# A change to a kernel

A Trainium2 kernel in raw Bass. Each change is traced through the code before it is run; then its result is given, and at the end why.

## The inputs

From the reference program:

~~~python
D_MODEL = 1024
BATCH = 1
SEQ = 512
DEPTH = 2
GRID_W = 64
CTX_LEN = 256
N_MIXERS = 2
RMS_EPS = 1e-6
RW_HEAD = 64
RW_WIDTH = D_MODEL
RW_HEADS = RW_WIDTH // RW_HEAD
W_LORA = 64
A_LORA = 64
RW_IN_COLS = 4 * RW_WIDTH + 2 * (W_LORA + A_LORA)
RW_MIX_COLS = 3 * RW_WIDTH + 2 * (W_LORA + A_LORA)
GN_EPS = 64e-5
DA_HEADS = 8
DA_HEAD = 64
DA_VHEAD = 2 * DA_HEAD
DA_QW = DA_HEADS * 2 * DA_HEAD
DA_VW = DA_HEADS * DA_VHEAD
DA_GW = DA_VW
DA_IN_COLS = 2 * DA_QW + DA_VW + DA_GW
SUBLN_EPS = 1e-5
ROPE_THETA = 10000.0
ROPE_FREQS = DA_HEAD // 4
Q_BLOCK = 128
N_A = (DEPTH + 1) // 2
N_B = DEPTH // 2
HEAD_DIM = 64
N_HEADS_MOBA = 6
N_HEADS_DIL = 6
N_HEADS_MEM = 4
D_MOBA = N_HEADS_MOBA * HEAD_DIM
D_DIL = N_HEADS_DIL * HEAD_DIM
D_MEM = N_HEADS_MEM * HEAD_DIM
D_MIX = D_MOBA + D_DIL + D_MEM
D_IN = 4 * D_MOBA + 4 * D_DIL + 2 * D_MEM
N_MEM = 256
MOBA_BLOCK = 256
MOBA_TOPK = 3
MOBA_Q_CHUNK = 32
DIL_PATTERNS = ((128, 1), (512, 4), (2048, 16))
EPS = 1e-6
def setup_inputs(seed=0):
    out = dict(first_inputs(seed))
    for name, value in second_inputs(seed + 1).items():
        if name != "x":
            out[name + "_2"] = value
    return out
def setup_inputs(seed=0):
    import zlib
    import numpy as np
    out = dict(_drawn_inputs(seed))
    spreads = {}
    factors = {'norm_g': 6.221,
     'rw_w2': 8.0,
     'rw_a0': 7.242,
     'rw_a2': 7.408,
     'rw_gn_g': 45.395,
     'rw_gn_b': 42.481,
     'da_qn': 8.0,
     'da_kn': 8.0,
     'da_lam': 8.0,
     'da_subln': 64.0,
     'mem_2': 2.775,
     'norm_g_2': 8.0,
     'mem_norm_g_2': 25.204,
     'qk_g_2': 8.0}
    for name, (base, spread) in spreads.items():
        noise = np.random.default_rng([zlib.crc32(name.encode()), seed]).standard_normal(out[name].shape)
        drawn = base * np.exp(spread * noise) if base else spread * noise
        out[name] = jnp.asarray(drawn.astype(out[name].dtype))
    for name, factor in factors.items():
        out[name] = (out[name] * factor).astype(out[name].dtype)
    return out
~~~

## The kernel

This version passes the check below. Parts that the changes do not touch are left out, as marked.

~~~python
from collections import Counter, namedtuple
from contextlib import ExitStack
import math
import numpy as np
import concourse.bass as bass
from concourse import mybir
ALU = mybir.AluOpType
ACT = mybir.ActivationFunctionType
F32 = mybir.dt.float32
F32R = mybir.dt.float32r
AX = mybir.AxisListType
NCTX, NLAT, NT = 256, 512, 768
# ... lines 13 to 57 left out
        before, upto = (s < q, s <= q) if d == 0 else (s > q, s >= q)
# ... lines 59 to 85 left out
    mult = (dist <= 128).astype(f) + (dist % 4 == 0) + (dist % 16 == 0)
# ... lines 87 to 122 left out
def run(gen):
    for _ in gen:
        pass
# ... lines 126 to 132 left out
class Place:
    def __init__(self, nc, ctx, T):
        self.nc, self.ctx, self.T = nc, ctx, T
        self.s = Signals(*[ctx.enter_context(nc.semaphore(n)) for n in NAMES])
        self.at = Counter()
        self.top = 0
        self.psum = ctx.enter_context(nc.psum_tensor("ps", [128, 8, 512], F32))
        self.con = self.sb(ctx, "con", [NCON])
        self.par = self.sb(ctx, "par", [NPAR])
        self.sm = self.sb(ctx, "sm", [160])
        self.modc = self.sb(ctx, "modc", [2, 24, 2])
        self.s0 = self.sb(ctx, "s0", [8, 2])
        self.AB = self.sb(ctx, "AB", [2, 8, 2])
        self.pcA = self.sb(ctx, "pcA", [8, 24])
# ... lines 147 to 153 stand in the diff
        end = place + (4 * math.prod(cols) + 31) // 32 * 32
        assert end <= SBUF_BYTES, name
        if at is None:
            c.callback(self.back_to, place)
            self.top = end
        return self.nc.alloc_sbuf_tensor_at(name, [128] + list(cols), dtype, offset=SBUF_BASE + place)
    def back_to(self, place):
        self.top = place
    def C(self, name, a=0, n=None):
        o, w = CCOLS[name]
        return self.con[:, o + a:o + (w if n is None else a + n)]
# ... lines 165 to 167 left out
    def count(self, name, n):
        v = self.at[name]
        self.at[name] += n
        return v
# ... lines 172 to 175 left out
class Weights:
    def __init__(self, K, c, name, plan):
        self.K, self.plan = K, plan
        self.raw = K.sb(c, name, [3, 8, 128])
        self.hi, self.lo = K.sb(c, name + "h", [2, 8, 128], F32R), K.sb(c, name + "l", [2, 8, 128], F32R)
        n = len(plan)
        self.sem = [K.s.w_raw0, K.s.w_raw1, K.s.w_raw2]
        self.raw0 = [K.count(f"w_raw{i}", 16 * len(range(i, n, 3))) for i in range(3)]
        self.hi0, self.lo0 = K.count("w_hi", n), K.count("w_lo", n)
        self.homes = {}
        p, self.first = K.at["prod"], []
        for _, k in plan:
            self.first.append(p)
            p += k
        K.at["prod"] = p
    def prod(self, n, j):
        return self.first[n] + j + 1
# ... lines 193 to 198 left out
    def halves(self, n):
        return self.homes.get(n) or (self.hi[:, n % 2], self.lo[:, n % 2])
    def split_hi(self, e, n):
        if n < len(self.plan):
            e.wait_ge(self.sem[n % 3], self.raw0[n % 3] + 16 * (n // 3 + 1))
            if n >= 2 and n not in self.homes:
                e.wait_ge(self.K.s.prod, self.used(n - 4 if n - 2 in self.homes else n - 2))
            e.activation(self.halves(n)[0], self.raw[:, n % 3], ACT.Copy).then_inc(self.K.s.w_hi, 1)
    def split_lo(self, e, n):
        if n < len(self.plan):
            e.wait_ge(self.K.s.w_hi, self.hi0 + n + 1)
            hi, lo = self.halves(n)
            e.tensor_tensor(lo, self.raw[:, n % 3], hi.bitcast(F32),
                            ALU.subtract).then_inc(self.K.s.w_lo, 1)
def product_pe(K, e, W, n, x, cols, banks, free, ready=None):
    hi, lo = x
# ... lines 215 to 230 left out
def product_part(K, e, W, n, x, k, bank):
    hi, lo = x
# ... lines 233 to 249 left out
def products_pe(K, e, W, x, parts, ready):
    hi, lo = x
# ... lines 252 to 254 left out
        for n, a, b, bank in parts:
# ... lines 256 to 267 left out
class Rstd:
    def __init__(self, K, name, times, sums=True):
        self.K = K
        s = K.s
        self.ss, self.ln, self.exp, self.m, self.p, self.r = (
            (s.ra_ss, s.ra_ln, s.ra_exp, s.ra_m, s.ra_p, s.ra_r) if name == "ra" else
            (s.rb_ss, s.rb_ln, s.rb_exp, s.rb_m, s.rb_p, s.rb_r) if name == "rb" else
            (s.nx_ss, s.nx_ln, s.nx_exp, s.nx_m, s.nx_p, s.nx_r) if name == "nx" else
            (s.nm_ss, s.nm_ln, s.nm_exp, s.nm_m, s.nm_p, s.nm_r))
        self.v0 = K.count(name + "_ln", times)
        self.ss0 = K.count(name + "_ss", times) if sums else 0
    def done(self, i):
        return self.v0 + i + 1
    def pe(self, e, i, m, lhs, sq):
        e.matmul(m, lhs, sq, start=True, stop=True).then_inc(self.ss, 1)
    def act(self, e, i, m, r, eps, n):
        v = self.v0 + i + 1
        self.K.exp_ln(e)
        e.wait_ge(self.ss, self.ss0 + i + 1)
        e.activation(r, m, ACT.Ln, scale=1.0 / n, bias=self.K.eps[eps]).then_inc(self.ln, 1)
        e.wait_ge(self.ln, v)
        e.activation(r, r, ACT.Exp, scale=-0.5).then_inc(self.exp, 1)
# ... lines 290 to 292 left out
    def dve_first(self, e, i, m, M, r, eps, n):
        e.wait_ge(self.exp, self.v0 + i + 1)
        e.scalar_tensor_tensor(out=M, in0=m, scalar=n * eps, in1=r, op0=ALU.add, op1=ALU.mult).then_inc(self.m, 1)
# ... lines 296 to 299 left out
    def pool(self, e, i, M, r):
        v = self.v0 + i + 1
        e.wait_ge(self.exp, v)
        e.wait_ge(self.m, v)
        e.tensor_tensor(M, M, r, ALU.mult).then_inc(self.p, 1)
        e.wait_ge(self.p, 2 * v - 1)
        e.tensor_tensor(M, M, r, ALU.mult).then_inc(self.p, 1)
    def dve_last(self, e, i, M, r):
        e.wait_ge(self.p, 2 * (self.v0 + i + 1))
# ... lines 309 to 315 stand in the diff
        self.sq, self.ss, self.mul, self.hi, self.lo_v, self.lo_p = (
# ... lines 317 to 324 stand in the diff
            self.R = K.sb(c, "R" + tag, [W])
        else:
            self.rows, self.R = like.rows, like.R
        self.cols, self.banks = spans(W), banks
        self.rs = Rstd(K, name, len(self.cols), False)
# ... lines 330 to 333 left out
    def pe_sum(self, e, k):
        e.wait_ge(self.sq, self.sq0 + k + 1)
        for j, (a, b) in enumerate(self.cols):
            m = e.matmul(self.K.psum[:, self.banks[j], 0:b - a], self.K.ones, self.rows[k % self.n][:, a:b],
                         start=k == 0, stop=k == 7)
        m.then_inc(self.ss, 1)
    def sums(self, j):
        a, b = self.cols[j]
        return self.K.psum[:, self.banks[j], 0:b - a], self.R[:, a:b], self.rows[-1][:, a:b]
# ... lines 343 to 349 stand in the diff
    def finished(self, e):
        self.wait_lo(e, 6)
        self.wait_lo(e, 7)
    def low(self, e, k):
# ... lines 354 to 359 stand in the diff
            m, r, _ = self.sums(j)
            self.K.exp_ln(e)
            e.activation(r, m, ACT.Ln, scale=1.0 / 1024, bias=self.K.eps[1e-6]).then_inc(self.rs.ln, 1)
            e.wait_ge(self.rs.ln, self.rs.done(j))
            e.activation(r, r, ACT.Exp, scale=-0.5).then_inc(self.rs.exp, 1)
    def dve_root(self, e):
        for j in range(len(self.cols)):
            m, r, M = self.sums(j)
            self.rs.dve_first(e, j, m, M, r, 1e-6, 1024.0)
            self.rs.dve_rest(e, j, M, r, 1024.0)
# ... lines 370 to 388 left out
    def act_tail(self, e):
# ... lines 390 to 410 left out
    def dve_tail(self, e, before=lambda: None):
        for j in range(len(self.cols)):
            m, r, M = self.sums(j)
# ... lines 414 to 429 left out
    def pool_tail(self, e):
        yield
        for k in range(1, 8, 2):
            self.low(e, k)
            yield
class Modulation:
    def __init__(self, K, layer, ring, mrow):
        self.K, self.layer, self.ring, self.mrow = K, layer, ring, mrow
        self.n = ring.shape[1]
        self.order = [divmod(i, 4) for i in range(24)]
        s = K.s
        self.sem = [s.mod_in0, s.mod_in1, s.mod_in2, s.mod_in3, s.mod_in4, s.mod_in5, s.mod_in6, s.mod_in7][:self.n]
        self.in0 = [K.count(f"mod_in{i}", 16 * (24 // self.n)) for i in range(self.n)]
        self.mm0, self.row0, self.out0 = (K.count("mod_" + w, k) for w, k in (("mm", 24), ("row", 6), ("out", 8)))
# ... lines 444 to 459 left out
        K = self.K
# ... lines 461 to 463 left out
    def dve_end(self, e, rows):
        K, AB = self.K, self.K.AB[:, self.layer]
# ... lines 466 to 470 left out
    def ready(self, e):
        e.wait_ge(self.K.s.mod_out, self.out0 + 8)
class Early(Modulation):
    def __init__(self, K, ring, mrow):
        super().__init__(K, 0, ring, mrow)
        self.tr0 = K.count("mod_tr", 6)
# ... lines 477 to 494 left out
        K = self.K
# ... lines 496 to 502 left out
    def scaled(self, e):
        e.wait_ge(self.K.s.mod_out, self.out0 + 6)
class Tiled(Modulation):
    def __init__(self, K, layer, ring, mrow):
        super().__init__(K, layer, ring, mrow)
# ... lines 508 to 521 left out
        self.K, T = K, K.T
# ... lines 523 to 529 left out
        self.hT = (K.sb(c, "hTh", [8, NT], F32R), K.sb(c, "hTl", [8, NT], F32R))
# ... lines 531 to 533 left out
        self.W = Weights(K, c, "wa", plan)
# ... lines 535 to 537 left out
        A = lambda k, s: K.AB[:, 0, k, s:s + 1]
        B = lambda k, s: K.modc[:, 0, k, s:s + 1]
# ... lines 540 to 542 left out
        self.ss = K.sb(c, "ss", [772])
        kb0, gbuf0, s90 = K.sb(c, "km0", [NT]), K.sb(c, "gbuf0", [2, NT]), K.sb(c, "s90", [9, NT])
        kb1 = K.sb(c, "km1", [NT])
        self.wp, self.er = K.sb(c, "wp", [2, 780]), K.sb(c, "er", [2, 780])
# ... lines 547 to 549 left out
        self.rs = Rstd(K, "ra", 16)
# ... lines 551 to 554 left out
        K = self.K
# ... lines 556 to 565 left out
        K, s, i = self.K, self.K.s, m % 2
# ... lines 567 to 589 left out
        K, s, i = self.K, self.K.s, m % 2
        pad, ss = self.pads[i], self.ss
# ... lines 592 to 614 left out
        K, s = self.K, self.K.s
# ... lines 616 to 653 left out
        K, s = self.K, self.K.s
# ... lines 655 to 663 left out
        K, s = self.K, self.K.s
        sq = self.sqb[:, 0, :]
# ... lines 666 to 693 left out
        K, s = self.K, self.K.s
# ... lines 695 to 703 left out
        K, s, S9 = self.K, self.K.s, self.s9[gp % 2]
        sq, rr = self.sqb[:, 0, :], self.sqb[:, 1, :]
# ... lines 706 to 747 left out
        K, s, u = self.K, self.K.s, gp % 2
# ... lines 749 to 754 left out
        K, s, u = self.K, self.K.s, gp % 2
        S9, k = self.s9[u], self.kb[u]
        kk, r = S9[:, 7, :], S9[:, 8, :]
        sq, rr, bonus = (self.sqb[:, z, :] for z in range(3))
# ... lines 759 to 817 left out
        K, s = self.K, self.K.s
# ... lines 819 to 842 left out
        K, s, u = self.K, self.K.s, gp % 2
# ... lines 844 to 847 left out
        K, s = self.K, self.K.s
# ... lines 849 to 874 left out
        K, s, S9 = self.K, self.K.s, self.s9[1]
        sq, rr = self.sqb[:, 0, :], self.sqb[:, 1, :]
# ... lines 877 to 910 left out
        K, s, S9, k = self.K, self.K.s, self.s9[1], self.kb[1]
        kk, r = S9[:, 7, :], S9[:, 8, :]
        sq, rr, bonus = (self.sqb[:, z, :] for z in range(3))
# ... lines 914 to 975 left out
        K, s = self.K, self.K.s
# ... lines 977 to 998 left out
        K = self.K
# ... lines 1000 to 1009 left out
    def pe(self, e, fill):
        K, s = self.K, self.K.s
        e.wait_ge(s.cs_silu, 1)
        e.wait_ge(s.con, 16)
        for i in range(16):
            self.mod.pe_part(e, i)
            if i < 8:
                self.norm.pe_sum(e, i)
            if i % 4 == 0 and i:
                self.mod.pe_turn(e, i // 4 - 1)
        self.mod.pe_turn(e, 3)
        self.pe_first(e)
        for c in (4, 5):
            self.mod.pe_turn(e, c)
        self.together(lambda gp: self.pe_project(e, gp), lambda gp: self.pe_post(e, gp),
                      self.pe_last(e), fill)
    def act(self, e, fill):
        K, s = self.K, self.K.s
# ... lines 1028 to 1053 left out
        K, s = self.K, self.K.s
# ... lines 1055 to 1099 left out
class Scan:
    def __init__(self, K, c, mix):
        self.K = K
# ... lines 1103 to 1105 left out
        K.sb(c, "room", [FRONT - (K.top - K.base) // 4])
        pair = lambda name, cols: [K.sb(c, f"{name}{i}", cols) for i in range(2)]
# ... lines 1108 to 1120 left out
        self.S = K.sb(c, "S", [2, 4, 64])
# ... lines 1122 to 1128 left out
        self.rs = Rstd(K, "ra", 16, False)
# ... lines 1130 to 1134 left out
        self.use, self.pp_use, self.ro_use, self.turn_use = [], {}, {}, {}
# ... lines 1136 to 1174 left out
        K, s, w, g, i = self.K, self.K.s, u % 2, u // 6, 6 - 2 * (u % 4)
# ... lines 1176 to 1199 left out
        K, s, ps, w = self.K, self.K.s, self.K.psum, u % 3
        i = self.pp_use[u]
        A, R = self.arrays(u)
# ... lines 1203 to 1249 left out
        s, ps, w, i = self.K.s, self.K.psum, u % 3, self.pp_use[u]
        both = ps[:, 0:2, :].rearrange("x k n -> x (k n)")
# ... lines 1252 to 1270 left out
        s, ps, w, i = self.K.s, self.K.psum, u % 3, self.pp_use[u]
# ... lines 1272 to 1323 left out
    def iv_at(self, u, a=None, v=None, mm=None):
        M, A, V = self.iv[u % 2]
# ... lines 1326 to 1331 left out
        K, ps = self.K, self.K.psum
# ... lines 1333 to 1350 left out
        ps = self.K.psum
# ... lines 1352 to 1367 left out
        K, s, ps, w = self.K, self.K.s, self.K.psum, u % 3
# ... lines 1369 to 1440 left out
        s, ps = self.K.s, self.K.psum
        x, (mm, a, v) = 2 + 2 * (u % 2), self.iv[u % 2]
        banks = ps[:, x:x + 2, :]
# ... lines 1444 to 1478 left out
        s, ps, w = self.K.s, self.K.psum, u % 3
        x, (mm, a, v) = 2 + 2 * (u % 2), self.iv[u % 2]
        banks = ps[:, x:x + 2, :]
# ... lines 1482 to 1529 left out
        s, ps = self.K.s, self.K.psum
        S = self.S
# ... lines 1532 to 1554 left out
        s, ps, S = self.K.s, self.K.psum, self.S
# ... lines 1556 to 1572 left out
        lo, hi = sorted(self.tile(u, d) for d in range(2))
# ... lines 1574 to 1590 left out
        K, s = self.K, self.K.s
        o, sq, rr, src, bg = self.buffers(gp)
# ... lines 1593 to 1609 left out
        K, s = self.K, self.K.s
        o, sq, rr, src, bg = self.buffers(gp)
# ... lines 1612 to 1629 left out
        K, s = self.K, self.K.s
        o, sq, rr, src, bg = self.buffers(gp)
# ... lines 1632 to 1647 left out
        K, s = self.K, self.K.s
        o, sq, rr, src, bg = self.buffers(gp)
        done, p = self.rs.done(2 * gp + 1), 6 * gp
# ... lines 1651 to 1709 left out
        K, s = self.K, self.K.s
# ... lines 1711 to 1727 left out
    def pe(self, e, fill, second):
        self.together(fill, second, lambda u: self.pe_prepare(e, u), lambda u: self.pe_invert(e, u),
                      lambda u: self.pe_chain(e, u), lambda gp: self.pe_readout(e, gp))
    def act(self, e, fill, second):
        self.together(fill, second, lambda u: self.act_prepare(e, u), lambda u: self.act_invert(e, u),
                      lambda u: self.none_chain(e, u), lambda gp: self.act_readout(e, gp))
# ... lines 1734 to 1741 left out
class Mid:
    def __init__(self, K, c, W, scan):
        self.K, self.W, self.scan, self.mod = K, W, scan, scan.mod
        self.yT = (K.sb(c, "yTh", [8, NT], F32R), K.sb(c, "yTl", [8, NT], F32R))
        bgl7 = K.sb(c, "bgl7", [2, NT])
        self.yr = [K.sb(c, f"yr{i}", [NT]) for i in range(4)]
        self.x = K.sb(c, "xTb", [8, NT])
        rows = K.top
        self.hT = None
        A = lambda k, s: K.AB[:, 1, k, s:s + 1]
        B = lambda k, s: K.modc[:, 1, k, s:s + 1]
        self.norm = Norm(K, c, "nx", "1", self.x, NT, [(0, 256, 1), (256, 768, 0)], A, B, None, 2, True, (0, 1))
        self.ros, self.bgl = (scan.ros, K.sb(c, "ro7", [3, NT])), (scan.bgl, bgl7)
        self.cols = spans(NT)
        self.ev0 = K.count("evac_v", 16)
# ... lines 1757 to 1764 left out
        K, s, scan = self.K, self.K.s, self.scan
# ... lines 1766 to 1782 left out
        K, s = self.K, self.K.s
# ... lines 1784 to 1813 left out
        K, s, rs = self.K, self.K.s, self.scan.rs
# ... lines 1815 to 1823 left out
        for gp, (o, sq, rr, src, bg), bank in self.pairs():
# ... lines 1825 to 1829 left out
        for gp, (o, sq, rr, src, bg), bank in self.pairs():
# ... lines 1831 to 1837 left out
        for gp, (o, sq, rr, src, bg), bank in self.pairs():
# ... lines 1839 to 1849 left out
        K, s, rs = self.K, self.K.s, self.scan.rs
        for gp, (o, sq, rr, src, bg), bank in self.pairs():
# ... lines 1852 to 1858 left out
        for gp, (o, sq, rr, src, bg), bank in self.pairs():
            for j, (a, b) in enumerate(self.cols):
                rs.dve_first(e, 2 * gp + j, K.psum[:, bank + j, 0:b - a], sq[:, a:b], rr[:, a:b], 64e-5, 64.0)
        for gp, (o, sq, rr, src, bg), bank in self.pairs():
# ... lines 1863 to 1886 left out
    def bank(k, j):
        return 2 + 2 * (k % 3) + j
    def pe_part(self, e, k, q0, q1):
        K, s, W = self.K, self.K.s, self.W
# ... lines 1891 to 1930 left out
class Diff:
    def __init__(self, K, c, W, hT, x2, norm):
# ... lines 1933 to 1940 left out
        self.tm = two("tma", [512])
        self.p = [[K.sb(c, f"p{q}{i}", [NT]) for i in range(3)] for q in range(2)]
        self.st = [K.sb(c, f"st{i}", [8]) for i in range(3)]
# ... lines 1944 to 1954 stand in the diff
            ("nr_sq", 24), ("nr_mul", 8), ("nr_rq", 512), ("nr_rk", 512), ("nr_sin", 16), ("nr_cos", 16), ("nr_sum", 16),
            ("tok_t", 16), ("tok_c", 16), ("sc_mm", 64), ("sm_max", 64), ("sm_neg", 64), ("sm_exp", 64),
# ... lines 1957 to 1960 left out
        for h in range(8):
            E = lambda i: (s.evac_a, self.ea0 + 6 * h + i)
            M = lambda i: (s.ra_m, self.ra.done(3 * h + i))
# ... lines 1964 to 1966 left out
    def take(self, e, i):
        if i >= 3:
            e.wait_ge(*self.use[i - 3])
        return i % 3
    def pe_product(self, e, n, W, i):
        ready = (lambda k: None)
        return product_pe(self.K, e, self.W, n, self.hT, self.cols[W], [q % 3 for q in i],
                          lambda j: self.take(e, i[j]), ready)
    def pe_project(self, e, h):
# ... lines 1976 to 1988 left out
        bank = self.take(e, i + 2)
# ... lines 1990 to 2011 left out
        for j, (a, c) in enumerate(((0, 4), (4, 6))):
            bank = self.take(e, i + 9 + j)
# ... lines 2014 to 2084 left out
        def scaled(buf, R, z, count):
            e.wait_ge(s.ra_r, self.ra.done(3 * h + count))
            e.wait_ge(s.nr_sum, 2 * h + z + 1)
            e.tensor_tensor(buf[:, :], buf[:, :], R[:, :], ALU.mult).then_inc(s.nr_mul, 1)
# ... lines 2089 to 2252 left out
    def act_attend(self, e, h):
        K, s, psum, b = self.K, self.K.s, self.K.psum, h % 2
        def scores(qt):
            z = 4 * h + qt
            st = self.st[z % 3]
            for cc in range(2):
# ... lines 2259 to 2262 left out
                e.activation(self.p[cc][z % 3][:, :], self.scored(h, qt, cc), ACT.Exp,
                             scale=self.rq[b][:, 2 * qt + cc:2 * qt + cc + 1], bias=st[:, cc:cc + 1], accum_out=st[:, 2 + cc:3 + cc]).then_inc(s.sm_exp, 1)
# ... lines 2265 to 2367 left out
    def pool_end(self, e, h):
        s = self.K.s
        e.wait_ge(s.pv_n, h + 1)
        e.wait_ge(s.evac_a, self.ea0 + 6 * h + 6)
        e.tensor_tensor(self.x2[:, h, :], self.x2[:, h, :], self.gb[h % 2][:, :], ALU.mult).then_inc(s.at_y, 1)
    def act_split(self, e, h):
        s = self.K.s
        e.wait_ge(s.prod, self.W.used(39))
# ... lines 2376 to 2383 stand in the diff
        e.wait_ge(s.yt_hi, h + 1)
        e.tensor_tensor(self.hT[1][:, h, 0:512], self.x2[:, h, :], self.hT[0][:, h, 0:512].bitcast(F32),
                        ALU.subtract).then_inc(s.yt_lo, 1)
    def together(self, project, attend, end, split, ahead):
        run(project(0))
        for h in range(7):
# ... lines 2390 to 2396 stand in the diff
            h += 1
        end(7)
# ... lines 2399 to 2408 left out
    def pe(self, e):
        ahead = self.pe_ahead(e)
        self.together(lambda h: self.pe_project(e, h), lambda h: self.pe_attend(e, h, ahead),
                      lambda h: self.pe_end(e, h), lambda h: None, lambda n: None)
        return ahead
    def act(self, e):
        K, s = self.K, self.K.s
        e.wait_ge(s.lam_v, 4)
        K.exp_ln(e)
        e.activation(K.sm[:, 64:66], K.sm[:, 64:66], ACT.Exp).then_inc(s.lam_e, 1)
        self.together(lambda h: self.act_project(e, h), lambda h: self.act_attend(e, h), lambda h: self.act_end(e, h),
                      lambda h: self.act_split(e, h), lambda n: self.act_ahead(e, n))
# ... lines 2421 to 2446 left out
class Second:
    def __init__(self, K, c, W, x2, diff):
# ... lines 2449 to 2453 left out
        self.nx, self.nm = [], []
        with ExitStack() as cl:
            self.mem = [K.sb(cl, "mem0", [8, 256], at=diff.end)]
            for l in range(2):
# ... lines 2458 to 2464 stand in the diff
                                    (7,), self.nm[0] if l else None))
            end = K.top
        self.aT = [K.sb(c, f"aTc{i}", [4, 512]) for i in range(3)]
        assert K.top >= end
        self.yT = half("yT2", 512)
        self.yo, self.vt = K.sb(c, "yo2", [512]), K.sb(c, "vt2", [512])
        self.qb, self.kb, self.vb, self.gb = two("qc", [512]), two("kc", [512]), two("vc", [4, 128]), two("gc", [512])
        sq = K.top
        self.sq, self.R, self.tm = two("sqc", [512]), two("Rc", [512]), two("tmc", [512])
# ... lines 2474 to 2485 stand in the diff
            ("sm_df", 256), ("tr_mm", 128), ("tr_a", 64), ("tr_v", 64), ("pv_mm", 16), ("at_y", 16), ("yt_hi", 16),
            ("yt_lo", 16))}
        self.use, self.use0 = [], []
        s = K.s
        for P in range(16):
            self.use0.append(len(self.use))
            E = lambda i: (s.evac_a, self.ea0 + 4 * P + i)
            M = lambda i: (s.ra_m, self.ra.done(2 * P + i))
# ... lines 2494 to 2501 left out
    def scaled(P):
        return P + 3 * (P // 8) + min(max(P % 8 - 3, 0), 3)
    def block(self, P):
        return 48 + 40 * (P // 8) + 4 * (P % 8)
    def take(self, e, i):
        if i >= 3:
            e.wait_ge(*self.use[i - 3])
        return i % 3
    def pe_product(self, e, n, x, w, i):
        return product_pe(self.K, e, self.W, n, x, [(0, w)], [i % 3], lambda j: self.take(e, i))
    def wide(self, P):
        return 512 if self.kind(P) < 2 else 256
# ... lines 2514 to 2540 stand in the diff
        run(pk)
        pv = self.pe_product(e, n + 2, src, w, i + 3)
# ... lines 2543 to 2549 stand in the diff
        pg = self.pe_product(e, n + 3, self.hT, 512, i + 5)
        next(pg)
        yield
        e.wait_ge(s.evac_a, self.ea0 + 4 * P + 3)
        bank = self.take(e, i + 6)
        for z in range(w // 128):
            m = e.transpose(psum[:, bank, 128 * z:128 * z + 128], self.vt[:, 128 * z:128 * z + 128], K.ident)
# ... lines 2557 to 2562 stand in the diff
        return self.mq[:, :], self.rq[P % 2][:, :], 8
    def act_project(self, e, P):
        K, s, psum, o = self.K, self.K.s, self.K.psum, self.c0
        n, i, b, w, t = self.block(P), self.use0[P], P % 2, self.wide(P), self.kind(P) < 2
        def evac(out, use, z):
            e.wait_ge(s.prod, self.W.prod(n + z, 0))
            e.activation(out, psum[:, use % 3, 0:out.shape[-1]], ACT.Copy).then_inc(s.evac_a, 1)
# ... lines 2570 to 2588 left out
        self.W.split_hi(e, n + 2)
        yield
# ... lines 2591 to 2611 stand in the diff
        return (self.K.s.nr_rk if z else self.K.s.nr_rq), self.c0[w] + 32 * self.turned(P) + 64
    def sp_turn(self, e, P, z):
        s, b = self.K.s, P % 2
        e.wait_ge(s.evac_a, self.ea0 + 4 * P + z + 1)
# ... lines 2616 to 2618 left out
    def dve_project(self, e, P):
        K, s, psum, o = self.K, self.K.s, self.K.psum, self.c0
        i, b, w, t = self.use0[P], P % 2, self.wide(P), self.kind(P) < 2
        q, k, sin = self.qb[b], self.kb[b], self.bc[:, 512:1024]
        def rstd(z, use):
# ... lines 2624 to 2630 stand in the diff
            e.tensor_tensor(self.tm[z][:, :], self.tm[z][:, :], sin, ALU.mult).then_inc(s.nr_sin, 1)
        def scaled(buf, z):
            if t:
                v = self.turned(P) + z + 1
                e.wait_ge(s.nr_sin, o["nr_sin"] + v)
                e.wait_ge(s.nr_cos, o["nr_cos"] + v)
                e.tensor_tensor(buf, buf, self.tm[z][:, :], ALU.add).then_inc(s.nr_sum, 1)
            if z == 0 and self.kind(P) != 1:
                return
            if t:
                e.wait_ge(s.nr_sum, o["nr_sum"] + v)
            e.wait_ge(s.ra_r, self.ra.done(2 * P + z))
            e.tensor_tensor(buf, buf, self.R[z][:, 0:buf.shape[-1]], ALU.mult).then_inc(s.nr_mul, 1)
        yield
# ... lines 2645 to 2650 stand in the diff
            turned(0)
        rstd(1, i + 4)
# ... lines 2653 to 2656 left out
            turned(1)
        scaled(k[:, 0:w], 1)
# ... lines 2659 to 2667 stand in the diff
        def turned(buf, z):
            e.wait_ge(*self.exchanged(P, z))
# ... lines 2670 to 2768 left out
    def act_attend(self, e, P):
        K, s, psum, o, b = self.K, self.K.s, self.K.psum, self.c0, P % 2
        def exponent(z):
# ... lines 2772 to 2777 left out
            e.activation(pp[:, 0:n], pp[:, 0:n] if self.kind(P) < 2 else psum[:, 4 + i % 2, 0:n], ACT.Exp,
                         scale=0.125 if self.kind(P) == 1 else self.rq[b][:, z:z + 1], bias=st[:, 1:2], accum_out=st[:, 2:3]).then_inc(s.sm_exp, 1)
        def finish(z):
            i, (qt, j), n = 8 * P + z, divmod(z, 2), self.keys(P, z)
            if j:
                e.wait_ge(s.tr_mm, o["tr_mm"] + i + 1)
                if P:
                    e.wait_ge(s.pv_mm, o["pv_mm"] + P)
# ... lines 2786 to 2795 stand in the diff
            self.W.split_hi(e, self.block(P) + 9)
        e.wait_ge(s.at_y, o["at_y"] + P + 1)
        if P >= 8:
            e.wait_ge(s.prod, self.W.used(87))
        e.activation(self.yT[0][:, P % 8, :], self.yo[:, :], ACT.Copy).then_inc(s.yt_hi, 1)
    def dve_attend(self, e, P):
        K, s, psum, o = self.K, self.K.s, self.K.psum, self.c0
        kind = self.kind(P)
        def maximum(z):
# ... lines 2805 to 2809 left out
            if kind < 2:
                w0 = (1024 if kind == 0 else 1536) + 384 - 128 * qt
                e.tensor_tensor_reduce(out=pp[:, 0:n], in0=psum[:, 4 + i % 2, 0:n], in1=self.bc[:, w0:w0 + n],
                                       scale=1.0, scalar=-3.0e38, op0=ALU.add, op1=ALU.max,
# ... lines 2814 to 2823 left out
        def scale(z):
# ... lines 2825 to 2840 left out
        e.wait_ge(s.evac_a, self.ea0 + 4 * P + 4)
        if P:
            e.wait_ge(s.yt_lo, o["yt_lo"] + P)
        e.tensor_tensor(self.yo[:, :], psum[:, 6, :], self.gb[P % 2][:, :], ALU.mult).then_inc(s.at_y, 1)
# ... lines 2845 to 2854 stand in the diff
        e.wait_ge(s.yt_hi, o["yt_hi"] + P + 1)
        e.tensor_tensor(self.yT[1][:, P % 8, :], self.yo[:, :], self.yT[0][:, P % 8, :].bitcast(F32),
                        ALU.subtract).then_inc(s.yt_lo, 1)
    def together(self, l, project, attend):
        run(project(8 * l))
        for P in range(8 * l, 8 * l + 7):
# ... lines 2861 to 2867 stand in the diff
        return self.yT, self.c0["yt_lo"] + 8 * l, self.ev0 + 8 * l
    def pe_out(self, e, l, ahead):
        K, s = self.K, self.K.s
        y, lo0, ev = self.from_y(l)
        e.wait_ge(s.tok_c, self.c0["tok_c"] + 8 * l + 8)
        run(ahead)
        e.wait_ge(s.yt_lo, lo0 + 8)
        for k in range(8):
# ... lines 2876 to 2880 left out
            if l < 1 and k:
                self.nx[l + 1].pe_sum(e, k - 1)
# ... lines 2883 to 2898 stand in the diff
                for m in {0: (0, 1, 2), 3: (3, 4, 5), 4: (6, 7)}.get(k, ()):
# ... lines 2900 to 2909 stand in the diff
            tail = self.nm[l + 1].dve_tail(e)
        else:
            tail = iter(())
        for k in range(8):
            if l < 0 and k in (0, 6):
                e.wait_ge(s.x1_in1 if k else s.x1_in0, 32 if k else 96)
            e.wait_ge(s.prod, self.W.prod(80 + 40 * l + k, 0))
            if l < 0:
                e.scalar_tensor_tensor(out=self.x2[:, k, :], in0=K.psum[:, self.out_bank(l, k), :], scalar=K.modc[:, 1, 16 + k, 0:1],
                                       in1=self.x2[:, k, :], op0=ALU.mult, op1=ALU.add).then_inc(s.evac_v, 1)
# ... lines 2920 to 2938 stand in the diff
    def sp(self, e):
        K, s = self.K, self.K.s
        for k in range(8):
            if k in (0, 6):
                e.wait_ge(s.yt_lo, self.diff.c0["yt_lo"] + (8 if k else 6))
# ... lines 2944 to 2957 left out
    def pe(self, e, ahead):
# ... lines 2959 to 2965 stand in the diff
    def act(self, e):
        self.act_out(e, -1)
        for l in range(2):
            self.normed(e, l)
            self.together(l, lambda P: self.act_project(e, P), lambda P: self.act_attend(e, P))
            self.act_out(e, l)
# ... lines 2972 to 2985 left out
def build(nc, T):
    with ExitStack() as ctx:
# ... lines 2988 to 3008 left out
        with ExitStack() as c:
            mid = Mid(K, c, W, scan)
            hT = (K.sb(c, "hT1h", [8, NT], F32R), K.sb(c, "hT1l", [8, NT], F32R))
            mid.norm.hT, low = hT, K.top
        with ExitStack() as c:
            diff = Diff(K, c, W, hT, x2, mid.norm)
            assert K.top <= low - 2 * 24576
        second = Second(K, ctx, W, x2, diff)
        block = ctx.enter_context(nc.Block())
# ... lines 3018 to 3061 left out
def kernel(**inputs):
# ... lines 3063 to 3119 left out
    for k, a in arrays.items():
        a = _np.ascontiguousarray(a)
        feed["in_" + k] = a
        T[k] = nc.dram_tensor("in_" + k, a.shape, _mybir.dt.float32, kind="ExternalInput").ap()
    for k, shape in (("str", (8, 6, 128, 9, 128)), ("bg", (8, 128, 2, 768)),
                     ("y", (128, 8, 768))):
        T[k] = nc.dram_tensor("s_" + k + "_dram", shape, _mybir.dt.float32, kind="Internal").ap()
    T["x1"] = nc.dram_tensor("x1s", (128, 8, 768), _mybir.dt.float32, kind="Internal").ap()
    T["out"] = nc.dram_tensor("out_x", (128, 8, 512), _mybir.dt.float32, kind="ExternalOutput").ap()
# ... lines 3129 to 3132 left out
~~~

## The check

Each version is built for the chip and then run in the instruction-level simulator with its race detector on. The run must end, and the outputs must be finite and agree with the reference within bounds. A version can fail by a data race, a semaphore race, a deadlock, NaN or inf, wrong values, a read of memory that it has not written, or a refusal by the build. The simulator fills memory that was never written with NaN and refuses most reads of bytes that still belong to an earlier tile.

## Change 1, to the kernel above

~~~diff
--- before.py
+++ after.py
@@ -147,7 +147,7 @@
         self.base = self.top
         self.ident, self.ones, self.blk = self.C("ident"), self.C("ones"), self.C("blk")
         self.halves = self.con[:, CCOLS["blk"][0]:CCOLS["blk"][0] + 128:64]
-        self.eps = {v: self.C("eps", k, 1) for k, v in enumerate((1e-6, 1e-5, 64e-5, 1e-12))}
+        self.eps = {v: self.C("eps", k, 1) for k, v in enumerate((1e-6, 1e-5, 64e-5, 1e-12, 0.0))}
         self.table = [""]
     def sb(self, c, name, cols, dtype=F32, at=None):
         place = self.top if at is None else at
@@ -309,7 +309,7 @@
         e.scalar_tensor_tensor(out=r, in0=M, scalar=1.5, in1=r, op0=ALU.subtract, op1=ALU.mult,
                                reverse0=True).then_inc(self.r, 1)
 class Norm:
-    def __init__(self, K, c, name, tag, x, W, streams, A, B, hT, n, own, banks, like=None):
+    def __init__(self, K, c, name, tag, x, W, streams, A, B, hT, n, own, banks, like=None, late=False):
         s = K.s
         self.K, self.x, self.W, self.streams, self.A, self.B, self.hT, self.n, self.own = (
             K, x, W, streams, A, B, hT, n, own)
@@ -317,8 +317,9 @@
             (s.nx_sq, s.nx_ss, s.nx_mul, s.nx_hi, s.nx_lo_v, s.nx_lo_p) if name == "nx" else
             (s.nm_sq, s.nm_ss, s.nm_mul, s.nm_hi, s.nm_lo_v, s.nm_lo_p))
         self.sq0, self.ss0, self.mul0, self.hi0, self.lv0, self.lp0 = (
-            K.count(name + w, k) for w, k in (("_sq", 8), ("_ss", 8), ("_mul", 8), ("_hi", 8), ("_lo_v", 4),
-                                              ("_lo_p", 4)))
+            K.count(name + w, k) for w, k in (("_sq", 8), ("_ss", 8), ("_mul", 0 if late else 8), ("_hi", 8),
+                                              ("_lo_v", 8 if late else 4), ("_lo_p", 0 if late else 4)))
+        self.late = late
         self.add0 = K.count("nx_add", 8) if B is not None else None
         if like is None:
             self.rows = [K.sb(c, f"row{i}" + tag, [W]) for i in range(n)]
@@ -343,7 +344,9 @@
     def place(self, k):
         return self.x[:, k, :] if self.own else self.rows[k % self.n][:, :]
     def wait_lo(self, e, k):
-        if k % 2 == 0:
+        if self.late:
+            e.wait_ge(self.lo_v, self.lv0 + k + 1)
+        elif k % 2 == 0:
             e.wait_ge(self.lo_v, self.lv0 + k // 2 + 1)
         else:
             e.wait_ge(self.lo_p, self.lp0 + k // 2 + 1)
@@ -354,6 +357,13 @@
         e.wait_ge(self.hi, self.hi0 + k + 1)
         e.tensor_tensor(self.hT[1][:, k, 0:self.W], self.place(k), self.hT[0][:, k, 0:self.W].bitcast(F32),
                         ALU.subtract).then_inc(self.lo_p if k % 2 else self.lo_v, 1)
+    def act_raw(self, e, k):
+        e.activation(self.hT[0][:, k, 0:self.W], self.x[:, k, :], ACT.Copy, scale=self.A(k, 0)).then_inc(self.hi, 1)
+    def dve_raw(self, e, k):
+        e.wait_ge(self.hi, self.hi0 + k + 1)
+        e.scalar_tensor_tensor(out=self.hT[1][:, k, 0:self.W], in0=self.x[:, k, :], scalar=self.A(k, 0),
+                               in1=self.hT[0][:, k, 0:self.W].bitcast(F32), op0=ALU.mult,
+                               op1=ALU.subtract).then_inc(self.lo_v, 1)
     def act_root(self, e):
         e.wait_ge(self.ss, self.ss0 + 8)
         for j in range(len(self.cols)):
@@ -1944,11 +1954,9 @@
         self.aT = two("aT", [6, 512])
         self.end = K.top
         self.out_banks = (0, 1, 4)
-        tm = self.end - sum((4 * math.prod(v) + 31) // 32 * 32 for v in ([512],) * 2 + ([NT],) * 6 + ([8],) * 3 +
-                            ([6, 512],) * 2)
         room = [K.sb(c, f"wo{i}", [8, 128], F32R, at=at)[:, :, :] for i, at in
-                enumerate((self.end + 8192, self.end + 12288, self.end + 16384, tm))]
-        W.homes.update({42: room[0:2], 43: room[2:4]})
+                enumerate((self.end + 8192, self.end + 12288))]
+        W.homes[42] = room
         self.ra, self.rb = Rstd(K, "ra", 24), Rstd(K, "rb", 8)
         self.ea0, self.ev0 = K.count("evac_a", 48), K.count("evac_v", 8)
         self.c0 = {w: K.count(w, n) for w, n in (
@@ -2376,8 +2384,6 @@
         e.wait_ge(s.at_y, h + 1)
         e.activation(self.hT[0][:, h, 0:512], self.x2[:, h, :], ACT.Copy).then_inc(s.yt_hi, 1)
     def act_ahead(self, e, n):
-        if n == 43:
-            e.wait_ge(self.K.s.nr_mul, 8)
         self.W.split_hi(e, n)
     def pool_split(self, e, h):
         s = self.K.s
@@ -2390,7 +2396,7 @@
             pace((attend(h), 12), (project(h + 1), 11))
         h = 0
         for _ in attend(7):
-            if h in (3, 6, 8):
+            if h in (3, 6):
                 ahead(41 + (h - 3) // 2)
             if 0 < h < 7 or h == 9:
                 split(min(h - 1, 6))
@@ -2458,7 +2464,7 @@
                 A = lambda k, s, l=l: K.Q("ng2", 8 * l + k, 1)
                 Am = lambda k, s, l=l: K.Q("mng2", 8 * l + k, 1)
                 self.nx.append(Norm(K, cl, "nx", "n", x2, 512, [(0, 512, 0)], A, None, self.hT, 3, False, (6,),
-                                    self.nx[0] if l else None))
+                                    self.nx[0] if l else None, True))
                 if l == 0:
                     self.mem.append(K.sb(cl, "mem1", [8, 256]))
                 self.nm.append(Norm(K, cl, "nm", "m", self.mem[l], 256, [(0, 256, 0)], Am, None, self.hm, 3, False,
@@ -2474,12 +2480,15 @@
         self.rq, self.mq = two("rqc", [8]), K.sb(c, "mqc", [8])
         self.pr = [K.sb(c, f"pc{i}", [512]) for i in range(4)]
         self.st = [K.sb(c, f"stc{i}", [8]) for i in range(4)]
-        room = [K.sb(c, f"wp{i}", [8, 128], F32R, at=at)[:, :, :] for i, at in enumerate((sq + 8192, sq, sq + 4096))]
-        room.append(K.sb(c, "wp3", [8, 128], F32R)[:, :, :])
+        room = [K.sb(c, f"wp{i}", [8, 128], F32R, at=at)[:, :, :] for i, at in enumerate((sq + 8192, sq))]
+        self.Rx, self.Mx, self.Rt = K.sb(c, "Rx", [512]), K.sb(c, "Mx", [512]), K.sb(c, "Rt", [8])
+        for nx in self.nx:
+            nx.R = self.Rx
         assert K.top <= SBUF_BYTES - 16384
-        W.homes.update({z: pair for l in range(2) for z, pair in ((82 + 40 * l, room[0:2]), (83 + 40 * l, room[2:4]))})
+        W.homes.update({82: room, 122: room})
         self.ra = Rstd(K, "ra", 32)
         self.ea0, self.ev0 = K.count("evac_a", 64), K.count("evac_v", 16)
+        self.add0, self.mul0 = K.count("nx_add", 4), K.count("nx_mul", 16)
         self.c0 = {w: K.count(w, n) for w, n in (
             ("nr_sq", 32), ("nr_mul", self.scaled(16)), ("nr_rq", 768), ("nr_rk", 768), ("nr_sin", 24), ("nr_cos", 24), ("nr_sum", 24),
             ("tok_t", 16), ("tok_c", 16), ("sc_mm", 128), ("sm_max", 128), ("sm_neg", 128), ("sm_exp", 128),
@@ -2514,27 +2523,39 @@
     def pe_project(self, e, P):
         K, s, psum, o = self.K, self.K.s, self.K.psum, self.c0
         n, i, b, w, t = self.block(P), self.use0[P], P % 2, self.wide(P), self.kind(P) < 2
-        src = self.hT if t else self.hm
+        src, nx = self.hT if t else self.hm, self.nx[P // 8]
+        if P % 8 == 6:
+            self.nm[P // 8].finished(e)
         if P % 8:
             yield from self.pe_product(e, n, self.hT, 512, i)
             pk = self.pe_product(e, n + 1, src, w, i + 1)
             next(pk)
         else:
-            nx = self.nx[P // 8]
+            def ready(k):
+                nx.wait_lo(e, k)
+                if k == 4:
+                    nx.pe_sum(e, 7)
             for j in range(2):
                 self.take(e, i + j)
             products_pe(K, e, self.W, self.hT, [(n + j, 0, 512, (i + j) % 3) for j in range(2)],
-                        lambda k: nx.wait_lo(e, k))
+                        ready)
             pk = iter(())
         yield
+        if P % 8 == 0:
+            e.wait_ge(nx.rs.r, nx.rs.done(0))
+            for qt in range(4):
+                e.matmul(psum[:, 6, qt:qt + 1], self.Rx[:, 128 * qt:128 * qt + 128], K.ident[:, 0:1], start=True,
+                         stop=True)
         e.wait_ge(s.nr_sq, o["nr_sq"] + 2 * P + 1)
         bank = self.take(e, i + 2)
+        e.wait_ge(s.nx_add, self.add0 + 2 * (P // 8) + 1)
         if self.kind(P) == 1:
-            self.ra.pe(e, 2 * P, psum[:, bank, :], K.blk, self.sq[0][:, :])
+            self.pe_sums(e, psum[:, bank, :], 0)
         else:
             for qt in range(4):
-                m = e.matmul(psum[:, bank, 2 * qt:2 * qt + 2], self.sq[0][:, 128 * qt:128 * qt + 128], K.halves,
-                             start=True, stop=True)
+                out, cut = psum[:, bank, 2 * qt:2 * qt + 2], slice(128 * qt, 128 * qt + 128)
+                e.matmul(out, self.sq[0][:, cut], K.halves, start=True, stop=False)
+                m = e.matmul(out, self.Mx[:, cut], K.ones[:, 0:2], start=False, stop=True)
             m.then_inc(self.ra.ss, 1)
         run(some(pk, 1))
         yield
@@ -2543,7 +2564,10 @@
         next(pv)
         yield
         e.wait_ge(s.nr_sq, o["nr_sq"] + 2 * P + 2)
-        self.ra.pe(e, 2 * P + 1, psum[:, self.take(e, i + 4), 0:w], K.blk, self.sq[1][:, 0:w])
+        if t:
+            self.pe_sums(e, psum[:, self.take(e, i + 4), :], 1)
+        else:
+            self.ra.pe(e, 2 * P + 1, psum[:, self.take(e, i + 4), 0:w], K.blk, self.sq[1][:, 0:w])
         run(some(pv, 1))
         yield
         run(pv)
@@ -2557,6 +2581,9 @@
         m.then_inc(s.tok_t, 1)
         run(pg)
         yield
+    def pe_sums(self, e, out, z):
+        e.matmul(out, self.K.blk, self.sq[z][:, :], start=True, stop=False)
+        e.matmul(out, self.K.ones, self.Mx[:, :], start=False, stop=True).then_inc(self.ra.ss, 1)
     def roots(self, P):
         if self.kind(P) == 1:
             return self.sq[0][:, :], self.R[0][:, :], 512
@@ -2591,21 +2618,22 @@
         if P >= 2:
             e.wait_ge(s.sm_exp, o["sm_exp"] + 8 * (P - 1))
         _, r, wr = self.roots(P)
-        self.ra.act(e, 2 * P, psum[:, (i + 2) % 3, 0:wr], r, 1e-6, 64.0)
+        self.ra.act(e, 2 * P, psum[:, (i + 2) % 3, 0:wr], r, 0.0, 64.0)
         square_evac(self.kb[b][:, 0:w], self.sq[1][:, 0:w], i + 1, 1)
         yield
         self.W.split_hi(e, n + 3)
         yield
-        self.ra.act(e, 2 * P + 1, psum[:, (i + 4) % 3, 0:w], self.R[1][:, 0:w], 1e-6, 64.0)
+        self.ra.act(e, 2 * P + 1, psum[:, (i + 4) % 3, 0:w], self.R[1][:, 0:w], 0.0 if t else 1e-6, 64.0)
         if P:
             e.wait_ge(s.tok_t, o["tok_t"] + P)
         evac(self.vt[:, 0:w], i + 3, 2)
         yield
         self.W.split_hi(e, n + 4)
         yield
-        e.wait_ge(s.prod, self.W.prod(n + 3, 0))
+        yield
+        e.wait_ge(s.nx_mul, self.mul0 + P + 1)
         K.table[0] = "silu"
-        e.activation(self.gb[b][:, :], psum[:, (i + 5) % 3, :], ACT.Silu).then_inc(s.evac_a, 1)
+        e.activation(self.gb[b][:, :], self.gb[b][:, :], ACT.Silu).then_inc(s.evac_a, 1)
         yield
     def exchanged(self, P, z):
         w = "nr_rk" if z else "nr_rq"
@@ -2624,7 +2652,7 @@
             M, r, wr = (self.sq[1][:, 0:w], self.R[1][:, 0:w], w) if z else self.roots(P)
             if P and z == 0:
                 e.wait_ge(s.ra_r, self.ra.done(2 * P - 2))
-            self.ra.dve_first(e, 2 * P + z, psum[:, use % 3, 0:wr], M, r, 1e-6, 64.0)
+            self.ra.dve_first(e, 2 * P + z, psum[:, use % 3, 0:wr], M, r, 1e-6 if z and not t else 0.0, 64.0)
             self.ra.dve_rest(e, 2 * P + z, M, r, 64.0)
         def turned(z):
             e.wait_ge(*self.exchanged(P, z))
@@ -2645,6 +2673,8 @@
         yield
         yield
         rstd(0, i + 2)
+        if P % 8 == 0:
+            e.tensor_copy(self.Rt[:, 0:4], psum[:, 6, 0:4]).then_inc(s.nx_add, 1)
         yield
         yield
         if t:
@@ -2659,9 +2689,17 @@
         if P >= 2:
             e.wait_ge(s.pv_mm, o["pv_mm"] + P - 1)
         e.wait_ge(s.tok_t, o["tok_t"] + P + 1)
-        e.tensor_copy(self.vb[b][:, 0:w // 128, :], psum[:, (i + 6) % 3, 0:w].rearrange(
-            "p (n c) -> p n c", c=128)).then_inc(s.tok_c, 1)
-        yield
+        if t:
+            e.wait_ge(s.nx_add, self.add0 + 2 * (P // 8) + 2)
+            for y in range(4):
+                m = e.tensor_scalar(self.vb[b][:, y, :], psum[:, (i + 6) % 3, 128 * y:128 * y + 128],
+                                    self.Rt[:, y:y + 1], None, ALU.mult)
+        else:
+            m = e.tensor_copy(self.vb[b][:, 0:2, :], psum[:, (i + 6) % 3, 0:w].rearrange("p (n c) -> p n c", c=128))
+        m.then_inc(s.tok_c, 1)
+        yield
+        e.wait_ge(s.prod, self.W.prod(self.block(P) + 3, 0))
+        e.tensor_tensor(self.gb[b][:, :], psum[:, (i + 5) % 3, :], self.Rx[:, :], ALU.mult).then_inc(s.nx_mul, 1)
     def pool_project(self, e, P):
         s, o, b, w, t, n = self.K.s, self.c0, P % 2, self.wide(P), self.kind(P) < 2, self.block(P)
         q, k, cos = self.qb[b], self.kb[b], self.bc[:, 0:512]
@@ -2786,10 +2824,8 @@
                 e.activation(self.aT[(2 * P + j) % 3][:, 0:n // 128, 128 * qt:128 * qt + 128],
                              psum[:, 7, 0:n].rearrange("p (n c) -> p n c", c=128), ACT.Copy).then_inc(s.tr_a, 1)
         for z, _ in enumerate(self.steps(lambda z: (exponent(z), exponent(z + 1)), lambda z: None, finish)):
-            if P % 8 == 7 and z in (1, 3):
-                if z == 3:
-                    e.wait_ge(s.nr_mul, o["nr_mul"] + self.scaled(P + 1))
-                self.W.split_hi(e, self.block(P) + 6 + z // 2)
+            if P % 8 == 7 and z == 1:
+                self.W.split_hi(e, self.block(P) + 6)
             yield
         if P % 8 == 6:
             K.exp_ln(e)
@@ -2845,10 +2881,9 @@
     def pool_attend(self, e, P):
         s, o = self.K.s, self.c0
         for z in range(10):
-            if P % 8 == 7 and z < 2:
-                if z == 0:
-                    e.wait_ge(s.nr_mul, o["nr_mul"] + self.scaled(P + 1))
-                self.W.split_lo(e, self.block(P) + 6 + z)
+            if P % 8 == 7 and z == 0:
+                e.wait_ge(s.nr_mul, o["nr_mul"] + self.scaled(P + 1))
+                self.W.split_lo(e, self.block(P) + 6)
             yield
         if P % 8 == 6:
             self.W.split_lo(e, self.block(P) + 9)
@@ -2861,7 +2896,7 @@
             pace((attend(P), 11), (project(P + 1), 9))
         run(attend(8 * l + 7))
     def out_bank(self, l, k):
-        return (self.diff.out_banks if l < 0 else (0, 1, 2))[k % 3]
+        return {6: 5, 7: 3}.get(k, (self.diff.out_banks if l < 0 else (0, 1, 2))[k % 3])
     def from_y(self, l):
         if l < 0:
             return self.diff.hT, self.diff.c0["yt_lo"], self.diff.ev0
@@ -2883,16 +2918,17 @@
             if l < 1:
                 for m in {2: (0, 1, 2), 4: (3, 4, 5), 5: (6, 7)}.get(k, ()):
                     self.nm[l + 1].pe_sum(e, m)
-        if l < 1:
-            self.nx[l + 1].pe_sum(e, 7)
     def act_out(self, e, l):
         s, ev = self.K.s, self.from_y(l)[2]
         if l < 1:
             nx, nm = self.nx[l + 1], self.nm[l + 1]
             tail = nm.act_tail(e)
         for k in range(8):
+            if k:
+                self.W.split_hi(e, 82 + 40 * l + k)
             if l < 1:
                 e.wait_ge(s.evac_v, ev + k + 1)
+                nx.act_raw(e, k)
                 nx.act_square(e, k)
                 if k == 0:
                     e.wait_ge(s.mem_in, 16 * l + 32)
@@ -2900,10 +2936,8 @@
                     nm.act_square(e, m)
                 if k >= 6:
                     run(some(tail, 5))
-            if 0 < k < 7:
-                self.W.split_hi(e, 83 + 40 * l + k)
         if l < 1:
-            run(nx.act_tail(e))
+            nx.act_root(e)
     def dve_out(self, e, l):
         K, s = self.K, self.K.s
         if l < 1:
@@ -2920,19 +2954,23 @@
             else:
                 e.tensor_tensor(self.x2[:, k, :], K.psum[:, self.out_bank(l, k), :], self.x2[:, k, :],
                                 ALU.add).then_inc(s.evac_v, 1)
+            if l < 1 and k:
+                self.nx[l + 1].dve_raw(e, k - 1)
             if k >= 6:
                 run(some(tail, 5))
         if l < 1:
-            run(self.nx[l + 1].dve_tail(e))
+            nx = self.nx[l + 1]
+            nx.dve_raw(e, 7)
+            e.wait_ge(nx.ss, nx.ss0 + 8)
+            e.tensor_scalar(self.Mx[:, :], K.psum[:, 6, :], 5e-7 / 1024, 5e-13, ALU.mult, ALU.add).then_inc(s.nx_add, 1)
+            nx.dve_root(e)
     def pool_out(self, e, l):
         tail = self.nm[l + 1].pool_tail(e) if l < 1 else iter(())
         for k in range(8):
-            if 0 < k < 7:
-                self.W.split_lo(e, 83 + 40 * l + k)
+            if k:
+                self.W.split_lo(e, 82 + 40 * l + k)
             if k >= 6:
                 run(some(tail, 3))
-        if l < 1:
-            run(self.nx[l + 1].pool_tail(e))
     def normed(self, e, l):
         self.nm[l].finished(e)
         self.nx[l].finished(e)
@@ -2959,7 +2997,6 @@
         self.pe_out(e, -1, ahead)
         e.wait_ge(self.K.s.tables, 64)
         for l in range(2):
-            self.nm[l].finished(e)
             ahead = self.pe_ahead(e, l)
             self.together(l, lambda P: self.pe_project(e, P), lambda P: self.pe_attend(e, P, ahead))
             self.pe_out(e, l, ahead)
~~~

### Trace

1. The hunks in order.
 - `K.eps` gains `0.0` as column 4 of constant "eps".
 - `Norm` gains `late`: `_mul` 8→0, `_lo_v` 4→8, `_lo_p` 4→0 counts; `wait_lo` follows. `act_raw` and `dve_raw` are new.
 - Diff: home 43 is gone, home 42 stays at `end+8192` and `end+12288`; `ahead` runs for 41 and 42 only.
 - Second: homes 82 and 122 at `sq+8192` and `sq`; `wp3` removed; `Rx`, `Mx`, `Rt` added; new counts `nx_add` 4 and `nx_mul` 16.
 - `pe_project`: `pe_sum(7)` moves into `ready(4)`; Rx is turned into bank 6 columns 0:4; Mx is added to the q and k sums; `nm.finished` moves to P%8==6.
 - ACT, DVE: eps 0, `vb` scaled by `Rt`, `gb` scaled by `Rx` before Silu, one more ACT yield.
 - Out stage: banks 5 and 3 for k = 6, 7; splits at 82+40l+k for k = 1..7; `act_root` and `dve_root` instead of the tails.

2. Algebra. With raw h = x·A, q is short by factor r, so the 64-wide sum needs 64·1e-6/r² = 6.4e-5·(S/1024 + 1e-6). `Mx` is `S*5e-7/1024 + 5e-13`, and a ones matmul over 128 rows multiplies by 128: 6.4e-5·S/1024 + 6.4e-11. These match. The immediates passed to `dve_first` are 0.0, right because the sum already holds the term. For P = 6, 7 the k side comes from normalised `hm` and keeps 1e-6. v takes `Rt` when `t`, and g takes `Rx` for all P. Every consumer of raw h is compensated.

3. Does `K.eps[0.0]` read a zero? It is `con[:, o+4:o+5]`. The width of "eps" lies in left-out lines. `C` does not check the width. A wrong bias would spoil the seed of the root. Not decidable from the printed lines; it remains a risk.

4. Weight splits, l = -1. Ahead: 41 at h=3, 42 at h=6. `act_out` splits 42+k: 43 at k=1 through 49 at k=7, so none is skipped. Split 43 waits for `used(41)`, product k=1. Split 44 has 42 in homes and waits for `used(40)`. Split 45 waits for `used(43)`, product k=3, while ACT is at k=3 with squares 0..2 issued, which are what PE's earlier `pe_sum` calls need. At k=7, split 49 waits for `used(47)`, which needs no later ACT work. Blocks 48 and 49 are ready for project(0). For l=0 the same holds with 83..89; for l=1, `n < len(self.plan)` guards the excess. Pool walks the same indices. No cycle.

5. Home 82: hi overlies `tm`, unused for P = 6, 7 (`t` false); lo overlies `sq`, and Pool still waits `nr_mul` to `scaled(P+1)`. Unchanged in substance and closed.

6. Space: `wp3` was 4096 bytes; Rx + Mx + Rt is 2048+2048+32 = 4128. Growth is 32 bytes; the total cannot be formed.

7. Could Rx or Mx overlie `diff.hT`, still read by the output products? ACT writes Rx after `e.wait_ge(self.ss, self.ss0 + 8)`, DVE writes Mx after the same value. The eighth increment comes from `pe_sum(7)` in project(8l), behind all output products on PE. The Trainium skill's TensorE page says matmuls complete in program order. Closed.

8. `hT` is now written from k=0. For l=0 the wait on `evac_v` ev+1 implies output product 0, behind all layer-0 projections on PE. For l=-1, product 0 follows `yt_lo` lo0+8, hence Diff's attention. The address of Second's `hT` is in left-out lines; the square rows were already written at that moment.

9. Output banks. project(8) starts with i = 56 if seven uses per P hold, so banks 2 and 0, and `ready(0)` waits only for lo 0. Are k=3 and k=5 evacuated? At k=7 PE runs `pe_sum(6)`, which waits for square 6, and ACT squares only after `evac_v` ev+7. So k ≤ 6 is out, and k=7 lies in bank 3, outside 0..2. Banks 5 and 3 have finished their attention readers, since `yt_lo` 8 lies behind them. Closed.

10. Root start. ACT `act_root` waits on `ss`, fed by `pe_sum(7)` in `ready(4)`. That waits on lo 5 and square 8; `dve_raw` 0..7 precede DVE's own wait on `ss`, and ACT's raw and square 7 precede `act_root`. No deadlock.

11. Bank 6 after the sum. On `ss` = 8, DVE reads `K.psum[:, 6, :]` for Mx and ACT reads the same bank for Ln. Nothing orders the two reads. The Trainium skill's PSUM page states that two engines on one bank and quadrant collide on the chip, reads against reads included. As data there is no race: neither writes, and both follow PE. Whether the simulator's detector reports a read-read pair is not settled by the printed lines. `dve_first` reads later, after `exp`. This is the sharpest suspicion and stays open.

12. Turn of Rx: PE waits `nx.rs.r` at `done(0)`, behind both bank-6 readers, and writes columns 0:4. DVE's `Rt` copy follows `rstd(0)`, which waits for `exp`, behind `ra.ss` raised by later PE matmuls. Attention's write of bank 6 comes behind `tok_c`, assuming its value product waits there; those lines are left out. Rx is equal on all partitions, so `ident[:, 0:1]` picks row 0 correctly.

13. `nx_add`: Mx gives add0+1, Rt gives +2, then +3, +4, all from DVE. PE waits `+2*(P//8)+1`, vb waits +2. `nx_mul` rises once per P, and Silu waits P+1. Values match. `gb` is written by DVE behind its own earlier read for P-2. Silu runs in place after the wait. The bank stays reserved until `evac_a`, later than the DVE read.

14. Group flags: in each qt the halves matmul starts and Mx accumulates at once on the same columns, so a later start in the bank harms nothing finished. `dve_raw` reads x2 written by DVE itself; its `hi` wait lies behind `evac_v`. The `vb` loop raises the semaphore on the last of four; the PSUM page calls the VectorE queue strict FIFO.

15. `nm.finished` left PE's start. `hm` is first read at P%8==6, behind the moved wait. Bank 7 transposes in attend(0) depend on ACT probabilities, and ACT passed `normed` first.

16. ACT's extra yield delays Silu relative to attend(P). DVE's `gb` also moved behind one yield. Full yield counts are left out; no cycle appears in the printed part.

17. Weighing. No certain fault was found. The riskiest access is the pair of unordered reads of bank 6 (step 11), forecast B if the detector counts it; next is the fifth eps column (step 3). The riskiest reuse otherwise, banks 0..2, is closed by `pe_sum(6)` and banks 5 and 3. The forecast is a pass with moderate confidence.

Verdict before the run: it passes the check (chance of passing: 64 in 100).

### Result

The version failed with a data race.

~~~text
PsumBankConflict: PSUM bank conflict (core 0): Activation READ(ps) and the earlier DVE READ(ps) both use PSUM bank 6, partitions 0-31, and nothing orders them: the earlier instruction is DVE instruction #1259 and engine Activation is only synchronized with DVE instructions through #1256.
Prior Instruction I-8859 : DVE TensorScalarPtr wait:S[nx_ss]>=24 out=[dt.float32@Mx_218_set:[[512, 128], [1, 512]]] in=[dt.float32@ps_set+3072:[[4096, 128], [1, 512]], 0.00000000048828125, 0.0000000000005] op0=AluOpType.mult reverse0=False op1=AluOpType.add reverse1=False apply_transpose=False is_tensor_scalar_addr=False is_scalar_tensor_tensor=False is_tensor_tensor_scan=False negate_second_output=False  update:S[nx_add]++1
Current Instruction I-4582 : ACT Activation wait:S[nx_ss]>=24 out=[dt.float32@Rx_217_set:[[512, 128], [1, 512]]] in=[dt.float32@ps_set+3072:[[4096, 128], [1, 512]], dt.float32@con_49_set+384:[[400, 128], [1, 1]], 0.0009765625, 0] func=ActivationFunctionType.Ln  update:S[nx_ln]++1
  Fi
~~~

## Trying a fix

Step 11 found it: DVE #1259 (I-8859, writing `Mx`) and ACT I-4582 (`Ln` into `Rx`) both read bank 6 behind only `nx_ss` >= 24. The message is cut at "Fi". DVE must wait for `nx_ln`; `Ln` needs nothing from `Mx`, so no cycle forms.

~~~diff
--- before.py
+++ after.py
@@ -2963,4 +2963,5 @@
             nx.dve_raw(e, 7)
             e.wait_ge(nx.ss, nx.ss0 + 8)
+            e.wait_ge(nx.rs.ln, nx.rs.done(0))
             e.tensor_scalar(self.Mx[:, :], K.psum[:, 6, :], 5e-7 / 1024, 5e-13, ALU.mult, ALU.add).then_inc(s.nx_add, 1)
             nx.dve_root(e)
~~~

The added wait puts the `Mx` read after the completed `Ln`, and the following `Exp` touches only `Rx`. `dve_first` already waits for `exp`, so both layers are covered. The wait adds no increment and no space, and ACT needs nothing from DVE after the sum, so no deadlock follows. Remaining risks are the unprinted width of "eps", which sets what `K.eps[0.0]` reads, and a second fault in the new bank reuse that this message hid. Chance of passing: 82 in 100.

The patched version passed the check.

The run confirms that ordering the `Mx` read behind `Ln` clears the conflict, and the two risks named in the forecast, the "eps" column and bank reuse, did not fail the check; the patched version was not run on a chip. The patch cures the fault with one real wait. It gives up the overlap of the two bank 6 reads. Mending `act_out` instead, with a wait on `nx_add` before `nx.act_root(e)`, would also order them; no run tested that.

## Why change 1 failed

The deciding rule is that ScalarE and VectorE accesses to one PSUM bank and 32-partition quadrant must be ordered, reads against reads included. It comes from the Trainium skill's PSUM page. Before the change `dve_out` ran `dve_tail`, whose lines after `m, r, M = self.sums(j)` are left out, so how it ordered its read is not shown. In the changed `dve_out`, `dve_root` reads the sum through `dve_first`, which opens with a wait on `exp`, behind the Ln read; the new `Mx` read stands ahead of that wait.

A chip can be harmed: the page measured ScalarE-read with VectorE-read as `PSUM_COLLISION`, mostly with wrong data. This kernel on a chip is not run.

The trace in hindsight. Step 11 found the exact pair, bank and missing order, and cited the collision rule. It then said "As data there is no race: neither writes" and left open whether the detector reports two reads. The cited page includes reads against reads, and the check runs with its race detector on. Both waits stand printed with the same value, so the step should have ended as a finding. Step 17 then wrote "No certain fault was found" and forecast a pass against its own sharpest evidence.

Step 3's doubt over `self.C("eps", k, 1)` with 0.0 is no fault seen by the check: the patched version keeps that line. The 32-byte growth in step 6 recounts correctly.

To carry over. When a change adds an access to a PSUM bank and quadrant that another engine also accesses, such as a VectorE read of a sum that ScalarE reads, look for waits that put one access after the other's completion. Two waits on the producer's same semaphore value give none, and two reads of one bank and quadrant count as a conflict.
